# A change to a kernel

A Trainium2 kernel in raw Bass. Each change is traced through the code before it is run; then its result is given, and at the end why.

## The inputs

From the reference program:

~~~python
D_MODEL = 1024
BATCH = 1
SEQ = 1024
DEPTH = 2
DEC_BATCH = 1
DEC_SEQ = 32
PAST_LEN = 512
CHUNK = 64
ROPE_THETA = 10000.0
EPS = 1e-6
NEG_BIG = -1e30
LB_FLOOR = 1e-20
H_A = 6
DA = 32
DV_A = 64
H_B = 5
D_B = 64
H_I = 4
D_I = 64
TOPK_MAX = 256
H_C = 5
DK_C = 64
DV_C = 64
MIX = H_A * DV_A + H_B * D_B + H_C * DV_C
D_FF = 2816
CONV_W = 3
QB_A = 128
QB_B = CHUNK
IN_SIZES = (H_A * 2 * DA, H_A * 2 * DA, H_A * DV_A,
            H_B * D_B, H_B * D_B, H_B * D_B,
            H_I * D_I, D_I, H_I,
            H_C * DK_C, H_C * DK_C, H_C * DV_C, H_C * DV_C)
W_IN = int(sum(IN_SIZES))
IN_OFFSETS = tuple(int(o) for o in np.cumsum(IN_SIZES)[:-1])
kernel_name = "hymba_style_diff_dsa_hgrn2_streaming_step"
F32 = jnp.float32
_drawn_inputs = setup_inputs
def setup_inputs(seed: int = 0) -> dict:
    key = jax.random.key(seed)
    ks = jax.random.split(key, 25)
    def nrm(k, shape, scale):
        return scale * jax.random.normal(k, shape, F32)
    return {
        "x_prompt": nrm(ks[0], (BATCH, SEQ, D_MODEL), 1.0),
        "x_sample": nrm(ks[1], (DEC_BATCH, DEC_SEQ, D_MODEL), 1.0),
        "cache_a_k": nrm(ks[2], (DEPTH, DEC_BATCH, PAST_LEN, H_A, 2 * DA), 1.0),
        "cache_a_v": nrm(ks[3], (DEPTH, DEC_BATCH, PAST_LEN, H_A, DV_A), 1.0),
        "cache_b_k": nrm(ks[4], (DEPTH, DEC_BATCH, PAST_LEN, H_B, D_B), 1.0),
        "cache_b_v": nrm(ks[5], (DEPTH, DEC_BATCH, PAST_LEN, H_B, D_B), 1.0),
        "cache_b_kidx": nrm(ks[6], (DEPTH, DEC_BATCH, PAST_LEN, D_I), 1.0),
        "state_c": nrm(ks[7], (DEPTH, DEC_BATCH, H_C, DK_C, DV_C), 0.3),
        "state_ffn_conv": nrm(ks[8], (DEPTH, DEC_BATCH, CONV_W - 1, D_FF), 1.0),
        "norm1": 1.0 + nrm(ks[9], (DEPTH, D_MODEL), 0.02),
        "w_in": nrm(ks[10], (DEPTH, D_MODEL, W_IN), D_MODEL ** -0.5),
        "lam_q1": nrm(ks[11], (DEPTH, DA), 0.1),
        "lam_k1": nrm(ks[12], (DEPTH, DA), 0.1),
        "lam_q2": nrm(ks[13], (DEPTH, DA), 0.1),
        "lam_k2": nrm(ks[14], (DEPTH, DA), 0.1),
        "a_norm": 1.0 + nrm(ks[15], (DEPTH, DV_A), 0.02),
        "c_lower": nrm(ks[16], (DEPTH, H_C * DK_C), 0.1),
        "c_norm": 1.0 + nrm(ks[17], (DEPTH, DV_C), 0.02),
        "w_out": nrm(ks[18], (DEPTH, MIX, D_MODEL), 0.5 * MIX ** -0.5),
        "norm2": 1.0 + nrm(ks[19], (DEPTH, D_MODEL), 0.02),
        "ffn_up": nrm(ks[20], (DEPTH, D_MODEL, 2 * D_FF), D_MODEL ** -0.5),
        "ffn_conv_w": nrm(ks[21], (DEPTH, CONV_W, D_FF), CONV_W ** -0.5),
        "ffn_conv_b": nrm(ks[22], (DEPTH, D_FF), 0.01),
        "ffn_down": nrm(ks[23], (DEPTH, D_FF, D_MODEL), 0.5 * D_FF ** -0.5),
        "final_norm": 1.0 + nrm(ks[24], (D_MODEL,), 0.02),
    }
def setup_inputs(seed=0):
    import zlib
    import numpy as np
    out = dict(_drawn_inputs(seed))
    spreads = {}
    factors = {'state_c': 3.891,
     'lam_q2': 3.852,
     'lam_k2': 5.946,
     'a_norm': 7.896,
     'c_norm': 24.656,
     'norm2': 2.79,
     'ffn_conv_b': 8.0,
     'final_norm': 8.109,
     'cache_b_k': 2.905}
    for name, (base, spread) in spreads.items():
        noise = np.random.default_rng([zlib.crc32(name.encode()), seed]).standard_normal(out[name].shape)
        drawn = base * np.exp(spread * noise) if base else spread * noise
        out[name] = jnp.asarray(drawn.astype(out[name].dtype))
    for name, factor in factors.items():
        out[name] = (out[name] * factor).astype(out[name].dtype)
    return out
~~~

## The kernel

This version passes the check below. Parts that the changes do not touch are left out, as marked.

~~~python
import concourse.bass as bass
from concourse import mybir
from contextlib import ExitStack
F32 = mybir.dt.float32
ALU = mybir.AluOpType
ACT = mybir.ActivationFunctionType
AX = mybir.AxisListType.X
P = 128
L, DM, TP, TS, PAST = 2, 1024, 1024, 32, 512
T = TP + TS
NJ, JW = 3, 352
KD = DM // P
HA, HB, HC, HI, D = 6, 5, 5, 4, 64
DFF = 2816
NF = DFF // P
NT = TP // P
# ... lines 17 to 19 left out
TOP_P, TOP_S = 256, (PAST + TS) // 4
# ... lines 21 to 25 left out
UNITS = [(i * P, P, (i + 1) * P) for i in range(NT)] + [(TP, TS, PAST + TS)]
NU = len(UNITS)
KEY0 = [0] * NT + [TP]
VT0 = [0] * NT + [NT]
GROUPS = [[list(range(a, min(a + 4, -(-nk // P)))) for a in range(0, -(-nk // P), 4)] for _, _, nk in UNITS]
GEND = [sum(len(g) for g in GROUPS[:i + 1]) for i in range(NU)]
NG = GEND[-1]
BOFF = [sum(u[2] for u in UNITS[:i]) for i in range(NU)]
NBIAS = sum(u[2] for u in UNITS)
# ... lines 35 to 38 left out
class Signal:
    every = []
    def __init__(self, ctx, nc, name, per=1):
        self.sem, self.per = ctx.enter_context(nc.semaphore(name)), per
        Signal.every.append(self)
    def at(self, n, k=None):
        return (n + 3) * self.per if k is None else (n + 2) * self.per + k
class Chain:
    def __init__(self, eng, sem, base=0):
        self.eng, self.sem, self.base, self.n = eng, sem, base, 0
# ... lines 49 to 65 left out
def build(nc, io):
    ctx = ExitStack()
    Signal.every = []
    with ctx:
        made = []
        def sb(c, name, shape):
            made.append(name)
            again = made.count(name) - 1
            return c.enter_context(nc.sbuf_tensor(name + str(again) * bool(again), shape, F32))
        def sem(name):
            return ctx.enter_context(nc.semaphore(name))
        def sig(name, per=1):
            return Signal(ctx, nc, name, per)
        ident = sb(ctx, "ident", [P, P])
# ... lines 80 to 93 left out
        PS = ctx.enter_context(nc.psum_tensor("PS", [P, 8, 512], F32))
        projT, projN = io["projT"], io["projN"]
        s_const, s_x = sem("s_const"), sem("s_x")
        HOLD[:] = [sem("waits_passed")]
        s_chain_setup, s_lowexp = sem("s_chain_setup"), sem("s_lowexp")
        s_par, s_lam, s_lamexp, s_chain_lam = sem("s_par"), sem("s_lam"), sem("s_lamexp"), sem("s_chain_lam")
        norm_sq, norm_used, norm_sum = sig("norm_sq", 8), sig("norm_used", 8), sig("norm_sum", 3)
        norm_root, norm_inv, norm_step = sig("norm_root"), sig("norm_inv"), sem("norm_step")
        pw_in = [sig("pw_in0", 16 * 10), sig("pw_in1", 16 * 9)]
        pt_mm, pt_ev = sig("pt_mm", 3), sig("pt_ev", 3)
        pt_swap, pt_sin, pt_cos, pt_sum = sig("pt_swap", 3), sig("pt_sin", 3), sig("pt_cos"), sig("pt_sum")
        pt_out = [sig("pt_out0", 16), sig("pt_out1", 16)]
        rope_in = sem("rope_in")
        pn_in = [sig("pn_in0", 16), sig("pn_in1", 16)]
        pn_mm, pn_ev = sig("pn_mm", 9), sig("pn_ev", 9)
        pn_out = [sig("pn_out0", 32), sig("pn_out1", 32)]
        ix_in, ix_dots, ix_relu, ix_acc = sem("ix_in"), sig("ix_dots", 28), sig("ix_relu", 28), sig("ix_acc", 28)
        ix_step, ix_pick = sem("ix_step"), sem("ix_pick")
        att = {}
        for g, maps in (("a", 2), ("b", 1)):
            att[g] = dict(
# ... lines 115 to 121 stand in the diff
        c_att, c_attd, c_attc = sig("c_att", NU), sig("c_attd", NU), sig("c_attc", NU)
        c_o, c_su, c_s, c_tail = sig("c_o", NU), sig("c_su", NU), sig("c_s", NU), sig("c_tail")
        c_out = [sig("c_out0", 16), sig("c_out1", 16)]
        c_abs, c_dstep = sem("c_abs"), sem("c_dstep")
        mg_in, mg_sq, mg_ss, mg_root, mg_silu = sem("mg_in"), sem("mg_sq"), sem("mg_ss"), sem("mg_root"), sem("mg_silu")
        mg_step, mg_cat, mg_tr, mg_ev = sem("mg_step"), sem("mg_cat"), sig("mg_tr", 18), sig("mg_ev", 18)
        sig_add = {}
        for g in ("wo", "wd"):
            sig_add[g] = dict(inn=[sig(f"{g}_in0", 16), sig(f"{g}_in1", 16)], mm=sig(f"{g}_mm", 3), add=sig(f"{g}_add", 3))
        up_in = [sig("up_in0", 16), sig("up_in1", 16)]
        up_a, up_g, up_ev, up_conv = sig("up_a", 3), sig("up_g", 3), sig("up_ev", 3), sig("up_conv")
        up_silu, up_mul, up_step, up_zero = sig("up_silu"), sig("up_mul", 3), sem("up_step"), sem("up_zero")
        up_tail = sem("up_tail")
        s_y, s_yout = sem("s_y"), sem("s_yout")
        with nc.Block() as block:
            consts = [(ident, "ident"), (ones, "ones"), (swapA, "swapA"), (swapB, "swapB"), (lmask, "lmask"),
                      (bmask, "bmask"), (fgain, "fgain"), (clow, "clow")]
            @block.sync
            def _(sp):
                for t, name in consts:
# ... lines 142 to 151 left out
            def _(act):
                act.wait_ge(s_chain_setup, 3)
                nc.scalar.activation(lower[:], lower[:], ACT.Exp).then_inc(s_lowexp, 1)
            @block.vector
            def _(dve):
# ... lines 157 to 161 left out
                step(nc.vector.tensor_tensor(lower[:], clow[:], mx.unsqueeze(1).to_broadcast([D, L, HC]), ALU.subtract))
                dve.wait_ge(s_lowexp, 1)
                step(nc.vector.tensor_tensor(sm, lower[:, 0, :], lower[:, 1, :], ALU.add))
                step(nc.vector.reciprocal(mx, sm))
                step(nc.vector.tensor_tensor(lbf[:], lower[:], mx.unsqueeze(1).to_broadcast([D, L, HC]), ALU.mult))
                step(nc.vector.tensor_tensor(lower[:, 0, :], lbf[:, 0, :], lbf[:, 0, :], ALU.subtract))
                step(nc.vector.tensor_tensor(sm, lbf[:, 0, :], lbf[:, 1, :], ALU.add))
                step(nc.vector.tensor_tensor(lower[:, 1, :], sm, lbf[:, 0, :], ALU.subtract))
                step(nc.vector.tensor_scalar(omlb[:], lower[:], -1.0, 1.0, ALU.mult, ALU.add))
                step(nc.vector.tensor_scalar(lbf[:], lower[:], 1e-20, None, ALU.max))
        def rms_norm(n, gain, dst, extra=None):
            with ExitStack() as c:
                sq = sb(c, "sq", [P, 2, T])
                inv = sb(c, "inv", [P, T])
                with nc.Block() as block:
                    @block.scalar
                    def _(act):
# ... lines 179 to 182 left out
                        nc.scalar.activation(inv[:].rearrange("p (j w) -> p j w", j=NJ), PS[:, 0:NJ, 0:JW], ACT.Sqrt,
                                             bias=epst[:], scale=1.0 / DM).then_inc(norm_root.sem, 1)
                    @block.tensor
                    def _(pe):
                        for k in range(KD):
                            pe.wait_ge(norm_sq.sem, norm_sq.at(n, k + 1))
                            for j in range(NJ):
                                mm = nc.tensor.matmul(PS[:, j, 0:JW], ones[:], sq[:, k % 2, cols(j)],
# ... lines 191 to 197 left out
                    def _(dve):
                        dve.wait_ge(norm_root.sem, norm_root.at(n))
                        nc.vector.reciprocal(inv[:], inv[:]).then_inc(norm_inv.sem, 1)
                        dve.wait_ge(norm_inv.sem, norm_inv.at(n))
                        for k in range(KD):
                            nc.vector.scalar_tensor_tensor(dst[:, k, :], xT[:, k, :], gain[:, k:k + 1], inv[:],
                                                           ALU.mult, ALU.mult).then_inc(norm_step, 1)
                    if extra:
                        extra(block)
        def load_params(l):
            with nc.Block() as block:
                @block.sync
                def _(sp):
                    sp.dma_start(par[:], io["params"][bass.ds(l, 1)].rearrange("o p c -> p (o c)")).then_inc(s_par, 16)
# ... lines 212 to 214 left out
                def _(act):
                    act.wait_ge(s_lam, l + 1)
                    nc.scalar.activation(par[:, P_LAM:P_LAM + 2], par[:, P_LAM:P_LAM + 2], ACT.Exp).then_inc(s_lamexp, 1)
                @block.vector
                def _(dve):
# ... lines 220 to 223 left out
                    step(nc.vector.tensor_tensor(par[:, P_LAM:P_LAM + 32], lam[:, 0, 0, :], lam[:, 0, 1, :], ALU.mult))
                    step(nc.vector.tensor_tensor(par[:, P_LAM + 32:P_LAM + 64], lam[:, 1, 0, :], lam[:, 1, 1, :], ALU.mult))
# ... lines 226 to 231 left out
        def project_features(l, xn):
            with ExitStack() as c:
# ... lines 234 to 238 left out
                with nc.Block() as block:
# ... lines 240 to 293 left out
                    def _(dve):
                        dve.wait_ge(rope_in, l * 64 + 64)
                        hold(dve)
                        def rope(n, s, k, t, swap, rows):
                            N, R = l * NPT + n, l * 14 + n
                            dve.wait_ge(pt_out[s].sem, pt_out[s].at(l * (10 - s) + k - 1))
                            for j in range(NJ):
                                dve.wait_ge(pt_swap.sem, pt_swap.at(R, j + 1))
                                nc.vector.tensor_tensor(out[:rows, s, cols(j)], PS[:rows, 6 + j % 2, 0:JW],
                                                        tab[:rows, t + 1, cols(j)], ALU.mult).then_inc(pt_sin.sem, 1)
# ... lines 304 to 327 left out
        def project_tokens(l, xn):
            with ExitStack() as c:
                w = sb(c, "nw", [P, 2, KD, CW])
                out = sb(c, "nout", [P, 2, NT + 1, CW])
                with nc.Block() as block:
# ... lines 333 to 341 left out
                    def _(pe):
                        def chunk(n, s, k):
                            N = l * NC4 + n
                            pe.wait_ge(pn_in[s].sem, pn_in[s].at(l * 2 + k))
                            for i in range(NU):
                                q0, nq, _ = UNITS[i]
# ... lines 348 to 354 left out
                    def _(act):
                        def evac(n, s, k):
# ... lines 357 to 367 left out
                            act.dma_start(rows[:, TP:T, :].rearrange("a p c -> p (a c)"),
                                           out[:TS, s, NT, :]).then_inc(pn_out[s].sem, 16)
# ... lines 370 to 373 left out
        def index_scores(l, bias):
# ... lines 375 to 377 left out
            with ExitStack() as c:
# ... lines 379 to 381 left out
                rl = sb(c, "rl", [P, 2, TP])
                work = sb(c, "work", [P, TP])
                top = sb(c, "top", [P, 8])
                nload = 6
                with nc.Block() as block:
                    @block.sync
                    def _(sp):
                        pt = projT[bass.ds(l, 1)]
                        pn = projN[bass.ds(l, 1), :, C_IW:C_IW + HI]
                        for dst, src in (
                                (iq[:], pt[:, R_IQ:R_IQ + HI * D, :].rearrange("a (h p) t -> p (a h) t", p=D)),
                                (ik[:, 0:TP], pt[:, R_IK:R_IK + D, 0:TP].rearrange("a p t -> p (a t)")),
                                (ik[:, TP + PAST:], pt[:, R_IK:R_IK + D, TP:T].rearrange("a p t -> p (a t)")),
                                (ik[:, TP:TP + PAST], io["kidx"][bass.ds(l, 1)].rearrange("a p t -> p (a t)")),
                                (iw[:, 0:NT, :], pn[:, 0:TP, :].rearrange("a (i p) c -> p (a i) c", p=P)),
                                (iw[:TS, NT, :], pn[:, TP:T, :].rearrange("a p c -> p (a c)"))):
                            sp.dma_start(dst, src).then_inc(ix_in, 16)
# ... lines 399 to 401 left out
                    def _(pe):
                        pe.wait_ge(ix_in, (l + 1) * 16 * nload)
                        for y, i in enumerate(units):
                            q0, nq, nk = UNITS[i]
                            for h in range(HI):
                                pe.wait_ge(ix_relu.sem, ix_relu.at(l, 4 * y + h - 1))
                                hold(pe)
                                for a in range(0, nk, 512):
                                    b = min(nk, a + 512)
                                    mm = nc.tensor.matmul(PS[:nq, 2 * (h % 2) + a // 512, 0:b - a], iq[:, h, q0:q0 + nq],
# ... lines 412 to 414 left out
                    def _(act):
                        for y, i in enumerate(units):
                            q0, nq, nk = UNITS[i]
                            for h in range(HI):
                                act.wait_ge(ix_dots.sem, ix_dots.at(l, 4 * y + h + 1))
                                act.wait_ge(ix_acc.sem, ix_acc.at(l, 4 * y + h - 1))
                                src = PS[:nq, 2 * (h % 2):2 * (h % 2) + 2, :].rearrange("p b w -> p (b w)")[:, 0:nk]
                                nc.scalar.activation(rl[:nq, h % 2, 0:nk], src, ACT.Relu, scale=D ** -0.5)\
                                    .then_inc(ix_relu.sem, 1)
                    @block.vector
                    def _(dve):
# ... lines 426 to 428 left out
                        nc.vector.tensor_scalar(iw[:, 0:NT, :], iw[:, 0:NT, :], HI ** -0.5, None, ALU.mult)
                        step(nc.vector.tensor_scalar(iw[:TS, NT, :], iw[:TS, NT, :], HI ** -0.5, None, ALU.mult))
                        for i in range(2):
                            step(nc.vector.memset(bias[:, BOFF[i]:BOFF[i + 1]], 0.0))
                            nc.vector.memset(bias[0:64, BOFF[i + 1] - 64:BOFF[i + 1]], 8 * NEG)
                        done = 0
                        for y, i in enumerate(units):
                            q0, nq, nk = UNITS[i]
                            wk = work[:nq, 0:nk]
                            for h in range(HI):
                                dve.wait_ge(ix_relu.sem, ix_relu.at(l, 4 * y + h + 1))
                                if h == 0:
                                    nc.vector.tensor_scalar(wk, rl[:nq, 0, 0:nk], iw[:nq, i, 0:1], None, ALU.mult)\
                                        .then_inc(ix_acc.sem, 1)
                                else:
                                    dve.wait_ge(ix_acc.sem, ix_acc.at(l, 4 * y + h))
                                    nc.vector.scalar_tensor_tensor(wk, rl[:nq, h % 2, 0:nk], iw[:nq, i, h:h + 1], wk,
                                                                   ALU.mult, ALU.add).then_inc(ix_acc.sem, 1)
                            dve.wait_ge(ix_acc.sem, ix_acc.at(l, 4 * y + 4))
                            if i < NT:
                                step(nc.vector.memset(work[0:64, nk - 64:nk], NEG))
# ... lines 450 to 453 left out
                                nc.vector.match_replace(wk, top[:nq, :], wk, SENTINEL).then_inc(ix_pick, 1)
                                dve.wait_ge(ix_pick, base + 2)
                                hold(dve)
                            r = rounds[y]
                            hold(dve)
                            with dve.Fori(0, r // 4) as it:
                                for z in range(4):
                                    pick(it * 8 + l * total + (done + 2 * z))
                            for z in range(r // 4 * 4, r):
                                pick(l * total + done + 2 * z)
                            done += 2 * r
                            step(nc.vector.tensor_scalar(bias[:nq, BOFF[i]:BOFF[i] + nk], wk, SENTINEL, 8 * NEG,
                                                         ALU.not_equal, ALU.mult))
                        assert step.n == isteps
                        hold(dve)
        def attention(l, g, heads, maps, cat, col0, bias=None):
            S = att[g]
            hw = D // maps
            scale = hw ** -0.5
# ... lines 473 to 485 stand in the diff
                ngm = sb(c, f"{g}ngm", [P, NU, maps])
                sums = sb(c, f"{g}sums", [P, NU, maps])
                rs = sb(c, f"{g}rs", [P, NU, maps])
                def bank(i, m):
                    return 2 * (m if maps == 2 else i % 2)
                def scores_of(i, m):
                    b = bank(i, m)
                    return PS[:UNITS[i][1], b:b + 2, :].rearrange("p b w -> p (b w)")[:, 0:UNITS[i][2]]
                with nc.Block() as block:
                    @block.sync
                    def _(sp):
                        def load(h, s, k):
                            n = l * heads + h
                            sp.wait_ge(S["pv"].sem, S["pv"].at(n - 2))
                            pt_ = projT[bass.ds(l, 1)]
                            pn = projN[bass.ds(l, 1), :, bass.ds(h * D + cv, D)]
                            rows = lambda r: pt_[:, bass.ds(h * D + r, D), :].rearrange("a p t -> p (a t)")
                            for dst, src in (
                                    (q[:, s, :], rows(rq)),
                                    (kb[:, s, 0:TP], rows(rk)[:, 0:TP]),
                                    (kb[:, s, TP + PAST:], rows(rk)[:, TP:T]),
                                    (kb[:, s, TP:TP + PAST], io[g + "k"][bass.ds(l, 1), bass.ds(h, 1)].rearrange("a b p t -> p (a b t)")),
                                    (v[:, s, 0:NT, :], pn[:, 0:TP, :].rearrange("a (i p) c -> p (a i) c", p=P)),
                                    (v[:, s, NT:NT + 4, :], io[g + "v"][bass.ds(l, 1), bass.ds(h, 1)].rearrange("a b p i c -> p (a b i) c")),
                                    (v[:TS, s, NT + 4, :], pn[:, TP:T, :].rearrange("a p c -> p (a c)"))):
                                sp.dma_start(dst, src).then_inc(S["inn"][s].sem, 16)
                        in_pairs(sp, 0, heads, load)
                    @block.tensor
                    def _(pe):
                        def head(h, s, k):
                            n = l * heads + h
                            pe.wait_ge(S["inn"][s].sem, S["inn"][s].at(l * ((heads + 1 - s) // 2) + k))
                            def score(i):
                                q0, nq, nk = UNITS[i]
                                for m in range(maps):
                                    if maps == 2:
                                        pe.wait_ge(S["exp"].sem, S["exp"].at(n, 2 * i + m - 1))
                                    else:
                                        pe.wait_ge(S["negmax"].sem, S["negmax"].at(n, done_before[i]))
                                    hold(pe)
                                    r = slice(hw * m, hw * (m + 1))
                                    for a in range(0, nk, 512):
                                        b = min(nk, a + 512)
                                        mm = nc.tensor.matmul(PS[:nq, bank(i, m) + a // 512, 0:b - a], q[r, s, q0:q0 + nq],
                                                              kb[r, s, KEY0[i] + a:KEY0[i] + b], start=True, stop=True)
                                    mm.then_inc(S["scores"].sem, 1)
                            def turn(i):
                                q0, nq, nk = UNITS[i]
                                pe.wait_ge(S["comb" if g == "a" else "exp"].sem, S["comb" if g == "a" else "exp"].at(n, i + 1))
                                g0 = GEND[i] - len(GROUPS[i])
                                for z, grp in enumerate(GROUPS[i]):
                                    pe.wait_ge(S["ptc"].sem, S["ptc"].at(n, g0 + z - 1))
                                    hold(pe)
# ... lines 539 to 549 stand in the diff
                                for kt in range(last + 1):
                                    kw = min(P, nk - kt * P)
# ... lines 552 to 562 stand in the diff
                        def head(h, s, k):
                            n = l * heads + h
                            def expo(i):
                                q0, nq, nk = UNITS[i]
                                for m in range(maps):
# ... lines 568 to 575 stand in the diff
                                q0, nq, nk = UNITS[i]
                                g0 = GEND[i] - len(GROUPS[i])
                                act.wait_ge(S["pv"].sem, S["pv"].at(n, done_before[i]))
                                for z, grp in enumerate(GROUPS[i]):
                                    act.wait_ge(S["tr"].sem, S["tr"].at(n, g0 + z + 1))
                                    kw = min(P, nk - grp[0] * P)
# ... lines 582 to 592 stand in the diff
                        def head(h, s, k):
                            n = l * heads + h
                            step = Chain(dve, S["step"], n * steps)
                            def maxima(i):
                                q0, nq, nk = UNITS[i]
                                for m in range(maps):
                                    dve.wait_ge(S["scores"].sem, S["scores"].at(n, maps * i + m + 1))
                                    if g == "a":
                                        sc = scores_of(i, m)
                                        if i < NT:
                                            b = bank(i, m) * 512 + nk - 64
                                            step(nc.vector.memset(PS[0:64, b // 512, b % 512:b % 512 + 64], NEG))
                                        step(nc.vector.tensor_reduce(mx[:nq, i, m:m + 1], sc, AX, ALU.max))
                                        nc.vector.tensor_scalar(ngm[:nq, i, m:m + 1], mx[:nq, i, m:m + 1], -scale, None, ALU.mult)\
                                            .then_inc(S["negmax"].sem, 1)
                                    else:
# ... lines 609 to 615 stand in the diff
                            def combine(i):
                                q0, nq, nk = UNITS[i]
# ... lines 618 to 649 stand in the diff
            with ExitStack() as c:
                zq = sb(c, "zq", [D, 2, T])
                zf = sb(c, "zf", [D, 2, T])
                v = sb(c, "cv", [P, 2, NU, D])
                s0 = sb(c, "s0", [D, 2, D])
                sout = sb(c, "sout", [D, 2, 2, D])
                eq = sb(c, "eq", [D, T])
                ef = sb(c, "ef", [D, T])
                sg = sb(c, "sg", [D, T])
                x2 = sb(c, "x2", [D, T])
                kk_ = sb(c, "ck", [D, T])
                b = sb(c, "cb", [D, T])
                e = sb(c, "ce", [D, 2, T])
                qL = sb(c, "qL", [D, 7, T])
                kL = sb(c, "kL", [D, 7, T])
                qe = sb(c, "qe", [D, T])
                kd = sb(c, "kd", [D, T])
                ebl = sb(c, "ebl", [D, NU])
                lc = sb(c, "lc", [D, 2, HC])
                lh = sb(c, "lh", [D, 2])
# ... lines 670 to 673 left out
                at_ = sb(c, "at", [P, 2, P])
# ... lines 675 to 677 left out
                def span(item):
                    return TP if item in (2, 3) else T
                with nc.Block() as block:
                    @block.sync
                    def _(sp):
                        def load(h, s, k):
# ... lines 684 to 686 left out
                            pt_ = projT[bass.ds(l, 1)]
                            pn = projN[bass.ds(l, 1), :, bass.ds(h * D + C_CI, D)]
                            rows = lambda r: pt_[:, bass.ds(h * D + r, D), :].rearrange("a p t -> p (a t)")
                            for dst, src in (
                                    (zq[:, s, :], rows(R_CQ)), (zf[:, s, :], rows(R_CF)),
                                    (v[:, s, 0:NT, :], pn[:, 0:TP, :].rearrange("a (i p) c -> p (a i) c", p=P)),
                                    (v[:TS, s, NT, :], pn[:, TP:T, :].rearrange("a p c -> p (a c)")),
                                    (s0[:, s, :], io["s0"][bass.ds(l, 1), bass.ds(h, 1)].rearrange("a b p c -> p (a b c)"))):
                                sp.dma_start(dst, src).then_inc(c_in[s].sem, 16)
                        in_pairs(sp, 0, HC, load)
                    @block.scalar
                    def _(act):
                        def head(h, s, k):
# ... lines 700 to 702 left out
                            nc.scalar.activation(eq[:], zq[:, s, :], ACT.Exp, scale=-1.0).then_inc(c_gate.sem, 1)
                            act.wait_ge(c_km.sem, c_km.at(n - 1))
                            nc.scalar.activation(ef[:], zf[:, s, :], ACT.Exp, scale=-1.0).then_inc(c_gate.sem, 1)
# ... lines 706 to 710 left out
                            nc.scalar.activation(ebl[:, 0:NT], b[:, 0:TP].rearrange("p (i w) -> p i w", w=P)[:, :, P - 1], ACT.Exp)
                            nc.scalar.activation(ebl[:, NT:NU], b[:, T - 1:T], ACT.Exp).then_inc(c_last.sem, 1)
                            for item in range(10):
# ... lines 714 to 716 left out
                                if item == 0:
                                    act.wait_ge(c_km.sem, c_km.at(n - 1))
                                    nc.scalar.activation(buf, b[:], ACT.Exp).then_inc(c_e.sem, 1)
                                elif item in (1, 8, 9):
                                    nc.scalar.activation(buf, buf, ACT.Exp).then_inc(c_e.sem, 1)
                                else:
                                    nc.scalar.activation(buf, buf, ACT.Abs).then_inc(c_abs, 1)
                                    act.wait_ge(c_abs, n * 6 + (item - 1))
                                    nc.scalar.activation(buf, buf, ACT.Exp, scale=-1.0).then_inc(c_e.sem, 1)
                            for t in range(NU):
# ... lines 727 to 729 left out
                                w = UNITS[t][1]
                                src = PS[:, t % 2, :]
                                if t < NT:
                                    nc.scalar.activation(at_[0:64, t % 2, 64:128], src[0:64, 0:64], ACT.Copy)
                                    nc.scalar.activation(at_[0:32, t % 2, 32:64], src[0:32, 64:96], ACT.Copy)
                                    nc.scalar.activation(at_[64:96, t % 2, 96:128], src[64:96, 64:96], ACT.Copy)
                                nc.scalar.activation(kdT[:w, t % 2, :], PS[:w, 2 + t % 2, 0:D], ACT.Copy).then_inc(c_attc.sem, 1)
                            act.wait_ge(c_s.sem, c_s.at(n))
                            act.dma_start(io["stateC"][bass.ds(l, 1), bass.ds(h, 1)].rearrange("a b p m c -> p (a b m) c"),
# ... lines 739 to 744 left out
                    def _(pool):
                        def head(h, s, k):
                            n = l * HC + h
                            pool.wait_ge(c_inv.sem, c_inv.at(n))
                            nc.gpsimd.tensor_tensor(eq[:], zq[:, s, :], eq[:], ALU.mult).then_inc(c_q.sem, 1)
# ... lines 750 to 752 left out
                            for item in range(10):
# ... lines 754 to 757 left out
                                dst = qe[:] if item == 0 else qL[:, item - 2, 0:w]
                                nc.gpsimd.tensor_tensor(dst, eq[:, 0:w], e[:, item % 2, 0:w], ALU.mult).then_inc(c_qm.sem, 1)
                        in_pairs(pool, 0, HC, head)
                    @block.vector
                    def _(dve):
# ... lines 763 to 765 left out
                        def head(h, s, k):
# ... lines 767 to 771 left out
                            nc.vector.reciprocal(eq[:], eq[:]).then_inc(c_inv.sem, 1)
# ... lines 773 to 781 left out
                            for t in range(NU):
                                q0, w, _ = UNITS[t]
# ... lines 784 to 807 left out
                            def kmul(item):
# ... lines 809 to 812 left out
                                dst = kd[:] if item == 1 else kL[:, min(item, 8) - 2, 0:w]
                                nc.vector.tensor_tensor(dst, kk_[:, 0:w], e[:, item % 2, 0:w], ALU.mult).then_inc(c_km.sem, 1)
# ... lines 815 to 822 left out
                            for t in range(NU):
# ... lines 824 to 838 left out
                                src = st[:, t % 2, :] if t < NT else s0[:, s, :]
                                dst = st[:, (t + 1) % 2, :] if t < NT - 1 else sout[:, s, t - NT + 1, :]
                                nc.vector.scalar_tensor_tensor(dst, src, ebl[:, t:t + 1], PS[:D, 6 + t % 2, 0:D],
                                                               ALU.mult, ALU.add).then_inc(c_s.sem, 1)
                            dve.wait_ge(c_o.sem, c_o.at(n))
                            oc = cat[:, :, bass.ds(h * D + col0, D)]
                            nc.vector.tensor_copy(oc[:, 0:NT, :], PS[:, 4, :].rearrange("p (i d) -> p i d", d=D))
                            nc.vector.tensor_copy(oc[:TS, NT, :], PS[:TS, 5, 0:D]).then_inc(c_tail.sem, 1)
# ... lines 847 to 849 left out
                    def _(pe):
                        def head(h, s, k):
# ... lines 852 to 855 left out
                            def products(t):
                                q0, w, _ = UNITS[t]
# ... lines 858 to 869 left out
                                nc.tensor.transpose(PS[:w, 2 + t % 2, 0:D], kd[:, q0:q0 + w], ident[:D, :D]).then_inc(c_att.sem, 1)
                            def outputs(t):
                                q0, w, _ = UNITS[t]
# ... lines 873 to 883 left out
                                dst = PS[:, 4, t * D:(t + 1) * D] if t < NT else PS[:TS, 5, 0:D]
# ... lines 885 to 894 left out
        def merge(l, cat, catT):
            with ExitStack() as c:
# ... lines 897 to 900 left out
                with nc.Block() as block:
                    @block.sync
                    def _(sp):
                        pn = projN[bass.ds(l, 1), :, C_CG:C_CG + HC * D]
                        sp.dma_start(cg[:, 0:NT, :], pn[:, 0:TP, :].rearrange("a (i p) c -> p (a i) c", p=P)).then_inc(mg_in, 16)
                        sp.dma_start(cg[:TS, NT, :], pn[:, TP:T, :].rearrange("a p c -> p (a c)")).then_inc(mg_in, 16)
# ... lines 907 to 909 left out
                    def _(act):
                        for g, nh, c0, pg in groups:
# ... lines 912 to 914 left out
                            nc.scalar.activation(sq[:TS, NT, 0:nh * D], cat[:TS, NT, c0:c0 + nh * D], ACT.Square).then_inc(mg_sq, 1)
# ... lines 916 to 922 left out
                        nc.scalar.activation(cg[:TS, NT, :], cg[:TS, NT, :], ACT.Silu).then_inc(mg_silu, 1)
                        for i in range(NU):
                            w = UNITS[i][1]
                            for z in range(2):
                                g = 2 * i + z
                                act.wait_ge(mg_tr.sem, mg_tr.at(l, g + 1))
                                src = PS[:, g % 8, :].rearrange("p (k w) -> p k w", w=P)[:, :, 0:w]
# ... lines 930 to 932 left out
                    def _(dve):
                        msteps = 6 + 3 * NU
                        step = Chain(dve, mg_step, l * msteps)
                        for g, nh, c0, pg in groups:
# ... lines 937 to 939 left out
                            nc.vector.tensor_reduce(ss[:TS, g, NT, 0:nh], sqh[:TS, NT], AX, ALU.add).then_inc(mg_ss, 1)
# ... lines 941 to 961 left out
                    def _(pe):
                        for i in range(NU):
                            q0, w, _ = UNITS[i]
# ... lines 965 to 974 left out
        def project_add(l, g, kt, src):
            S = sig_add[g]
            with ExitStack() as c:
                w = sb(c, g, [P, 2, kt, P])
                with nc.Block() as block:
                    @block.sync
                    def _(sp):
                        def load(n, s, k):
                            sp.wait_ge(S["mm"].sem, S["mm"].at(l * KD + n - 2))
                            sp.dma_start(w[:, s, :, :], io[g][bass.ds(l, 1), bass.ds(n, 1)]
                                         .rearrange("a b p (k c) -> p (a b k) c", c=P)).then_inc(S["inn"][s].sem, 16)
                        in_pairs(sp, 0, KD, load)
                    @block.tensor
                    def _(pe):
                        def tile(n, s, k):
                            N = l * KD + n
                            pe.wait_ge(S["inn"][s].sem, S["inn"][s].at(l * (KD // 2) + k))
                            for j in range(NJ):
                                pe.wait_ge(S["add"].sem, S["add"].at(N - 2, j + 1))
# ... lines 994 to 996 left out
                                mm.then_inc(S["mm"].sem, 1)
                        in_pairs(pe, 0, KD, tile)
                    @block.vector
                    def _(dve):
                        def tile(n, s, k):
                            N = l * KD + n
                            for j in range(NJ):
                                dve.wait_ge(S["mm"].sem, S["mm"].at(N, j + 1))
                                x = xT[:, bass.ds(n, 1), cols(j)].rearrange("p a t -> p (a t)")
                                nc.vector.tensor_tensor(x, PS[:, 3 * s + j, 0:JW], x, ALU.add).then_inc(S["add"].sem, 1)
                        in_pairs(dve, 0, KD, tile)
        def ffn_up(l, xn, hT):
            AW = T + 4
            CVW = AW - 2
            with ExitStack() as c:
# ... lines 1012 to 1015 left out
                tail = sb(c, "utail", [P, NF, 4])
                pieces = {0: [(0, 2, JW)], 1: [(JW, JW + 2, JW)],
                          2: [(2 * JW, 2 * JW + 2, TP - 2 * JW), (TP, TP + 4, TS)]}
                with nc.Block() as block:
                    @block.sync
                    def _(sp):
# ... lines 1022 to 1027 left out
                        sp.dma_start(io["tails"][bass.ds(l, 1)].rearrange("a p f c -> p (a f) c"), tail[:]).then_inc(up_tail, 16)
# ... lines 1029 to 1057 left out
                    def _(dve):
# ... lines 1059 to 1062 left out
                        def tile(n, s, k):
# ... lines 1064 to 1073 left out
                            nc.vector.scalar_tensor_tensor(cv[:, s, :], a[:, s, 0:AW - 2], cw[:, s, 0:1], cv[:, s, :],
                                                           ALU.mult, ALU.add).then_inc(up_conv.sem, 1)
# ... lines 1076 to 1084 left out
        with nc.Fori(0, L) as l:
# ... lines 1086 to 1091 left out
            with ExitStack() as c:
                cat = sb(c, "cat", [P, NU, DM])
                with ExitStack() as cb_:
                    bias = sb(cb_, "bias", [P, NBIAS])
# ... lines 1096 to 1116 left out
def kernel(**inputs):
# ... lines 1118 to 1137 left out
    def table(width):
        inv = (10000.0 ** (-np.arange(0, width, 2, dtype=np.float32).astype(np.float64) / width)).astype(np.float32)
# ... lines 1140 to 1181 left out
    def group(t0, t1, m):
        rows = lambda r0, h: pT[:, r0:r0 + h * D, t0:t1].reshape(L, h, D, t1 - t0).transpose(0, 3, 1, 2)[:, None]
        vals = lambda c0, h: pN[:, t0:t1, c0:c0 + h * D].reshape(L, 1, t1 - t0, h, D)
        tail = tl[:, :, :, 2 * m:2 * m + 2].transpose(0, 3, 2, 1).reshape(L, 1, 2, DFF)
# ... lines 1186 to 1188 left out
~~~

## The check

Each version is built for the chip and then run in the instruction-level simulator with its race detector on. The run must end, and the outputs must be finite and agree with the reference within bounds. A version can fail by a data race, a semaphore race, a deadlock, NaN or inf, wrong values, a read of memory that it has not written, or a refusal by the build. The simulator fills memory that was never written with NaN and refuses most reads of bytes that still belong to an earlier tile.

## Change 1, to the kernel above

~~~diff
--- before.py
+++ after.py
@@ -115,7 +115,7 @@
                 inn=[sig(f"{g}_in0", 16 * 7), sig(f"{g}_in1", 16 * 7)], scores=sig(f"{g}_scores", NU * maps),
                 negmax=sig(f"{g}_negmax", NU * maps), exp=sig(f"{g}_exp", NU * maps),
                 comb=sig(f"{g}_comb", NU), tr=sig(f"{g}_tr", NG), ptc=sig(f"{g}_ptc", NG),
-                pv=sig(f"{g}_pv", NU), tail=sig(f"{g}_tail"), step=sem(f"{g}_step"))
+                pv=sig(f"{g}_pv", NU), inv=sig(f"{g}_inv", NU), out=sig(f"{g}_out", NU), step=sem(f"{g}_step"))
         c_in = [sig("c_in0", 16 * 5), sig("c_in1", 16 * 5)]
         c_gate, c_inv, c_q, c_x, c_ln = sig("c_gate", 2), sig("c_inv"), sig("c_q"), sig("c_x"), sig("c_ln")
         c_d, c_e, c_qm, c_km, c_last = sig("c_d", 10), sig("c_e", 10), sig("c_qm", 8), sig("c_km", 8), sig("c_last")
@@ -473,13 +473,15 @@
             rq, rk, cv = (R_AQ, R_AK, C_AV) if g == "a" else (R_BQ, R_BK, C_BV)
             prev = {0: 0, 1: -1}
             done_before = [prev.get(i, i - 1) for i in range(NU)]
-            gdone = [0, GEND[7] - NG] + [GEND[i - 2] for i in range(2, NU)]
-            steps = 2 * NT + 2 * NU + 3 * NU if g == "a" else NU + 2
+            wb = 2 if g == "a" else 3
+            last_in_slot = [i - wb if i >= wb else max(z for z in range(NU) if z % wb == i) - NU for i in range(NU)]
+            gdone = [GEND[z] if z >= 0 else GEND[z + NU] - NG for z in last_in_slot]
+            steps = 2 * NT + 2 * NU + 3 * NU if g == "a" else NU
             with ExitStack() as c:
                 q = sb(c, f"{g}q", [D, 2, T])
                 kb = sb(c, f"{g}k", [D, 2, T + PAST])
                 v = sb(c, f"{g}v", [P, 2, NT + 5, D])
-                pm = sb(c, f"{g}p", [P, 2, maps, TP])
+                pm = sb(c, f"{g}p", [P, wb, maps, TP])
                 cb = sb(c, f"{g}c", [P, 2, TP]) if g == "a" else pm[:, :, 0, :]
                 pt = sb(c, f"{g}pt", [P, 2, NT, P])
                 mx = sb(c, f"{g}mx", [P, NU, maps])
@@ -539,11 +541,10 @@
                                     for kt in grp:
                                         kw = min(P, nk - kt * P)
                                         mm = nc.tensor.transpose(PS[:kw, 4 + (g0 + z) % 2, (kt % 4) * P:(kt % 4) * P + nq],
-                                                                 cb[:nq, i % 2, kt * P:kt * P + kw], ident[:nq, :nq])
+                                                                 cb[:nq, i % wb, kt * P:kt * P + kw], ident[:nq, :nq])
                                     mm.then_inc(S["tr"].sem, 1)
                                 pe.wait_ge(S["ptc"].sem, S["ptc"].at(n, GEND[i]))
-                                if i == 0:
-                                    pe.wait_ge(S["tail"].sem, S["tail"].at(n - 1))
+                                pe.wait_ge(S["out"].sem, S["out"].at(n - 1, i + 1))
                                 hold(pe)
                                 last = -(-nk // P) - 1
                                 dst = PS[:nq, 6, i * D:(i + 1) * D] if i < NT else PS[:nq, 7, 0:D]
@@ -552,11 +553,11 @@
                                     mm = nc.tensor.matmul(dst, pt[:kw, i % 2, kt, 0:nq], v[:kw, s, VT0[i] + kt, :],
                                                           start=(kt == 0), stop=(kt == last))
                                 mm.then_inc(S["pv"].sem, 1)
-                            score(0)
-                            for i in range(1, NU):
-                                score(i)
-                                turn(i - 1)
-                            turn(NU - 1)
+                            for i in range(NU + 2):
+                                if i < NU:
+                                    score(i)
+                                if i >= 2:
+                                    turn(i - 2)
                         in_pairs(pe, 0, heads, head)
                     @block.scalar
                     def _(act):
@@ -568,8 +569,10 @@
                                     act.wait_ge(S["negmax"].sem, S["negmax"].at(n, maps * i + m + 1))
                                     if maps == 2:
                                         act.wait_ge(S["comb"].sem, S["comb"].at(n, done_before[i]))
-                                    src = scores_of(i, m) if maps == 2 else pm[:nq, i % 2, 0, 0:nk]
-                                    nc.scalar.activation(pm[:nq, i % 2, m, 0:nk], src, ACT.Exp, bias=ngm[:nq, i, m:m + 1],
+                                    else:
+                                        act.wait_ge(S["inv"].sem, S["inv"].at(n - 1, i + 1))
+                                    src = scores_of(i, m) if maps == 2 else pm[:nq, i % wb, 0, 0:nk]
+                                    nc.scalar.activation(pm[:nq, i % wb, m, 0:nk], src, ACT.Exp, bias=ngm[:nq, i, m:m + 1],
                                                          scale=scale if maps == 2 else 1.0,
                                                          accum_out=sums[:nq, i, m:m + 1]).then_inc(S["exp"].sem, 1)
                             def copies(i):
@@ -582,11 +585,23 @@
                                     src = PS[:kw, 4 + (g0 + z) % 2, 0:len(grp) * P].rearrange("p (t w) -> p t w", w=P)
                                     nc.scalar.activation(pt[:kw, i % 2, grp[0]:grp[-1] + 1, 0:nq], src[:, :, 0:nq], ACT.Copy)\
                                         .then_inc(S["ptc"].sem, 1)
-                            expo(0)
-                            for i in range(1, NU):
-                                expo(i)
-                                copies(i - 1)
-                            copies(NU - 1)
+                            def output(i):
+                                q0, nq, nk = UNITS[i]
+                                act.wait_ge(S["pv"].sem, S["pv"].at(n, i + 1))
+                                o = PS[:nq, 6, i * D:(i + 1) * D] if i < NT else PS[:nq, 7, 0:D]
+                                by = 1.0
+                                if g == "b":
+                                    act.wait_ge(S["inv"].sem, S["inv"].at(n, i + 1))
+                                    by = rs[:nq, i, 0:1]
+                                nc.scalar.activation(cat[:nq, i, bass.ds(h * D + col0, D)], o, ACT.Copy, scale=by)\
+                                    .then_inc(S["out"].sem, 1)
+                            for i in range(NU + 3):
+                                if i < NU:
+                                    expo(i)
+                                if 2 <= i < NU + 2:
+                                    copies(i - 2)
+                                if i >= 3:
+                                    output(i - 3)
                         in_pairs(act, 0, heads, head)
                     @block.vector
                     def _(dve):
@@ -609,7 +624,7 @@
                                         dve.wait_ge(S["tr"].sem, S["tr"].at(n, gdone[i]))
                                         hold(dve)
                                         step(nc.vector.tensor_tensor_reduce(
-                                            out=pm[:nq, i % 2, 0, 0:nk], in0=scores_of(i, 0), in1=bias[:nq, BOFF[i]:BOFF[i] + nk],
+                                            out=pm[:nq, i % wb, 0, 0:nk], in0=scores_of(i, 0), in1=bias[:nq, BOFF[i]:BOFF[i] + nk],
                                             scale=scale, scalar=-3.4e38, op0=ALU.add, op1=ALU.max, accum_out=mx[:nq, i, 0:1]))
                                         nc.vector.tensor_scalar(ngm[:nq, i, 0:1], mx[:nq, i, 0:1], -1.0, None, ALU.mult)\
                                             .then_inc(S["negmax"].sem, 1)
@@ -618,32 +633,23 @@
                                 dve.wait_ge(S["exp"].sem, S["exp"].at(n, 2 * i + 2))
                                 step(nc.vector.reciprocal(rs[:nq, i, :], sums[:nq, i, :]))
                                 step(nc.vector.tensor_tensor(rs[:nq, i, 1:2], rs[:nq, i, 1:2], neglam[:nq, :], ALU.mult))
-                                step(nc.vector.tensor_scalar(pm[:nq, i % 2, 1, 0:nk], pm[:nq, i % 2, 1, 0:nk], rs[:nq, i, 1:2],
+                                step(nc.vector.tensor_scalar(pm[:nq, i % wb, 1, 0:nk], pm[:nq, i % wb, 1, 0:nk], rs[:nq, i, 1:2],
                                                              None, ALU.mult))
                                 dve.wait_ge(S["tr"].sem, S["tr"].at(n, gdone[i]))
-                                nc.vector.scalar_tensor_tensor(cb[:nq, i % 2, 0:nk], pm[:nq, i % 2, 0, 0:nk], rs[:nq, i, 0:1],
-                                                               pm[:nq, i % 2, 1, 0:nk], ALU.mult, ALU.add)\
+                                nc.vector.scalar_tensor_tensor(cb[:nq, i % wb, 0:nk], pm[:nq, i % wb, 0, 0:nk], rs[:nq, i, 0:1],
+                                                               pm[:nq, i % wb, 1, 0:nk], ALU.mult, ALU.add)\
                                     .then_inc(S["comb"].sem, 1)
+                            def invert(i):
+                                q0, nq, nk = UNITS[i]
+                                dve.wait_ge(S["exp"].sem, S["exp"].at(n, i + 1))
+                                dve.wait_ge(S["out"].sem, S["out"].at(n - 1, i + 1))
+                                nc.vector.reciprocal(rs[:nq, i, :], sums[:nq, i, :]).then_inc(S["inv"].sem, 1)
+                            finish = combine if g == "a" else invert
                             maxima(0)
                             for i in range(1, NU):
                                 maxima(i)
-                                if g == "a":
-                                    combine(i - 1)
-                            if g == "a":
-                                combine(NU - 1)
-                            dve.wait_ge(S["pv"].sem, S["pv"].at(n))
-                            o = PS[:, 6, :].rearrange("p (i d) -> p i d", d=D)
-                            oc = cat[:, :, bass.ds(h * D + col0, D)]
-                            if g == "a":
-                                nc.vector.tensor_copy(oc[:, 0:NT, :], o)
-                                nc.vector.tensor_copy(oc[:TS, NT, :], PS[:TS, 7, 0:D]).then_inc(S["tail"].sem, 1)
-                            else:
-                                dve.wait_ge(S["exp"].sem, S["exp"].at(n))
-                                step(nc.vector.reciprocal(rs[:, 0:NT, 0], sums[:, 0:NT, 0]))
-                                step(nc.vector.reciprocal(rs[:TS, NT, :], sums[:TS, NT, :]))
-                                nc.vector.tensor_tensor(oc[:, 0:NT, :], o, rs[:, 0:NT, :].to_broadcast([P, NT, D]), ALU.mult)
-                                nc.vector.tensor_scalar(oc[:TS, NT, :], PS[:TS, 7, 0:D], rs[:TS, NT, :], None, ALU.mult)\
-                                    .then_inc(S["tail"].sem, 1)
+                                finish(i - 1)
+                            finish(NU - 1)
                             assert step.n == steps
                         in_pairs(dve, 0, heads, head)
         def hgrn(l, cat, col0):
~~~

### Trace

1. The hunks, in order.
   - Signals: `tail` goes; `inv` and `out` (NU each) come, for both groups.
   - Constants: `wb` is 2 for a and 3 for b. `gdone` is derived from `last_in_slot`, `steps` for b drops to NU, and `pm` gets `wb` slots.
   - PE `turn`: `cb` slot becomes `i % wb`. The `tail` wait becomes `out.at(n - 1, i + 1)`, ahead of the PV matmul into bank 6 or 7.
   - PE order: `turn` trails `score` by two units.
   - ACT `expo`: for b, a wait on `inv` of the previous head; slots become `% wb`.
   - ACT `output(i)`: new reads of bank 6 (columns i*64) or bank 7, writing `cat` and incrementing `out`. Copies trail by two, outputs by three.
   - DVE: slot indices change. `invert` writes `rs` for b. The end-of-head `pv.at(n)` wait and the copies out of banks 6 and 7 are removed.

2. Constants. NU = 9 and the group counts are 1,1,1,1,2,2,2,2,2, so GEND = 1,2,3,4,6,8,10,12,14 and NG = 14.
   - For a, `last_in_slot` starts -1, -2, giving `gdone` = 0, -2, 1, 2, ..., exactly the old list.
   - For b it starts -3, -2, -1, giving -4, -2, 0, then GEND[i-3]. These name units 6, 7 and 8 of the previous head, the last users of slots 0, 1 and 2.
   - For b, only `tensor_tensor_reduce` still uses `step`: 9 calls, and `steps` = 9. For a, 16 + 18 + 27 is unchanged. The assertion holds.

3. Does the deeper skew deadlock group a?
   - PE issues score 0, 1, 2, turn 0, score 3, turn 1. `score(2)` waits for exp counts 3 and 4, which are unit 1.
   - `expo(2)` needs comb 1. DVE produces it in `combine(0)`, which comes before `maxima(2)`.
   - `turn(0)` needs `copies(0)`, which ACT issues after `expo(2)`. That needs `maxima(2)`, already fed by `score(2)`.
   - `combine(2)` needs tr 1, from `turn(0)`, which precedes `score(3)`.
   - Middle trip: `combine(5)` waits for GEND[3] = 4. `turn(3)` is issued after `score(5)` and before `score(6)`, and `combine(5)` itself follows `maxima(6)`.
   - Tail: `turn(7)`, `turn(8)`, `copies(7)`, `copies(8)` and `output(8)` need only earlier work. No cycle.

4. The same question for group b.
   - `maxima(3)` waits for tr 1 from `turn(0)`, which stands before `score(3)` on PE. `turn(0)` needs exp 1 and `copies(0)`; the latter follows `expo(2)` and needs `maxima(2)`, which is earlier on DVE.
   - `output(i)` needs inv i+1. `invert(i)` follows `maxima(i+1)`, or ends the head for unit 8.
   - `invert(i)` needs `out` of head n-1, and `expo(i)` needs `inv` of head n-1. Both lie in the past. No cycle.

5. SBUF reuse.
   - `pm` slot i%3 is rewritten only after the transposes of unit i-3.
   - `sums[:, i]` in b is rewritten after `inv.at(n - 1, i + 1)`. `rs[:, i]` in b is rewritten after `out.at(n - 1, i + 1)`, which follows ACT's read of it as the scale.
   - In a, `sums` is guarded by the comb wait.
   - `pt` slot i%2 is guarded in `copies` by `pv` at `done_before[i]`, so unit i-2 has finished. These close by their own waits.

6. Legality and space. `output` is an ACTIVATE Copy from PSUM to SBUF with 1.0 or a `[nq, 1]` scale; the Trainium skill gives ACTIVATE per-partition pointer scales. `rs[:nq, i, 0:1]` is written by `invert` before the wait on `inv` passes. `pm` for b grows by 1024 * 4 = 4096 bytes per partition. The total cannot be formed from the printed lines, but b's buffers remain smaller than a's, which carries a 16 KiB `pm` and an 8 KiB `cb`.

7. Bank 6 across heads. `turn(0)` of head n+1 writes columns 0:64 of bank 6. Could `output(7)` of head n still be reading that bank? Before its PV, `turn(0)` waits for `ptc` from `copies(0)` of head n+1. ACT is strict FIFO and issues that copy after `output(8)` of head n. Moreover, `copies(0)` follows `expo(2)`, well after the old outputs. Bank 7 in the next head is guarded by `out.at(n - 1, 9)`. This boundary closes.

8. Bank 6 inside one head. The removed DVE block read bank 6 only after `dve.wait_ge(S["pv"].sem, S["pv"].at(n))`, when PE had finished all nine units. Now `output(i)` waits only for `pv.at(n, i + 1)`. What keeps PE out of bank 6 while ACT reads it?
   - Take i = 0. At trip 3 ACT issues `expo(3)`, `copies(1)`, `output(0)`. `output(0)` reads `PS[:128, 6, 0:64]` once one pv increment of this head has arrived.
   - PE, after `score(3)`, runs `turn(1)`. Its PV matmuls write `PS[:128, 6, 64:128]`. Their gates are `ptc.at(n, GEND[1])` = 2 and `out.at(n - 1, 2)`.
   - The first gate is released by `copies(1)`, the instruction just before `output(0)` on ACT. The second concerns the previous head.
   - So completion of `copies(1)` lets PE write bank 6 just as ACT goes on to read it. No wait places `output(0)` before PV(1), and `output(0)` does not wait for PV(1).

9. Do disjoint columns save it? The Trainium skill's PSUM page says a TensorE write and a ScalarE read of one bank and quadrant at once is a `PSUM_COLLISION`, measured even at disjoint columns. Both accesses span partitions 0-127, hence all four quadrants. A semaphore has to guard the bank, not the address.

10. Middle and last trips. At i = 3, `copies(4)` completes group count 6; PE then starts five PV matmuls into columns 256:320 while ACT reads 192:256. At i = 6, `copies(7)` releases PV(7) into 448:512 against a read of 384:448. At i = 7, PV(8) goes to bank 7, so that pair is clean. Seven of nine units per head carry the overlap, in both groups.

11. Other banks. Transposes alternate banks 4 and 5, guarded by `ptc` at g0+z-1. Score banks are guarded by exp in a and by negmax in b. These remain whole-bank protections, so bank 6 is the exception.

12. Weighing. Slots, counts, chain steps and cross-head waits close, and values by byte address would be right. The fault is the unordered pair of PV(i+1) writing bank 6 and `output(i)` reading it. It is met first in the first head of the first attention call, and the issue order makes an overlap very likely. The forecast is a PSUM bank conflict; the remaining doubt is whether the detector judges disjoint columns of one bank by bank or by bytes.

Verdict before the run: it fails with a data race (chance of passing: 36 in 100).

### Result

The version failed with a data race.

~~~text
PsumBankConflict: PSUM bank conflict (core 0): PE WRITE(PS) and the earlier Activation READ(PS) both use PSUM bank 6, partitions 0-31, and nothing orders them: the earlier instruction is Activation instruction #166 and engine PE is only synchronized with Activation instructions through #165.
Prior Instruction I-4401 : ACT Activation out=[dt.float32@cat_set:R[Activation_tmp_4399][[9216, 128], [1, 64]]] in=[dt.float32@PS_set+3072:[[4096, 128], [1, 64]], 0, dt.float32@brs_set:[[9, 128], [1, 1]], 0] func=ActivationFunctionType.Copy  update:S[b_out]++1
Current Instruction I-3594 :  PE Matmult out=[dt.float32@PS_set+3136:[[4096, 128], [1, 64]]] in=[dt.float32@bv_set:[[1664, 128], [1, 64]], dt.float32@bpt_set+1024:[[2048, 128], [1, 128]]] start_tensor_calc=True stop_tensor_calc=False tile_size=(128, 128) tile_position=(0, 0) 
~~~

## Trying a fix

Step 8 found it: `PS_set+3072` is `output(0)` reading bank 6, `PS_set+3136` is unit 1's PV, and #165 is likely `copies(1)`, with the read at #166. PV of unit i must wait for `output(i - 1)`; the replaced `out` wait counted only the previous head.

~~~diff
--- before.py
+++ after.py
@@ -545,5 +545,5 @@
                                     mm.then_inc(S["tr"].sem, 1)
                                 pe.wait_ge(S["ptc"].sem, S["ptc"].at(n, GEND[i]))
-                                pe.wait_ge(S["out"].sem, S["out"].at(n - 1, i + 1))
+                                pe.wait_ge(S["out"].sem, S["out"].at(n, i))
                                 hold(pe)
                                 last = -(-nk // P) - 1
~~~

`at(n, i)` includes every output of the previous head and the first i of this one, so PV and output alternate on bank 6 in both groups. The new risk is a deadlock, but ACT reaches `output(i - 1)` directly after `copies(i)`, whose transposes precede the wait, and `invert(i - 1)` needs only earlier scores and transposes. No buffer grows. The remaining doubt is a later fault hidden by this first stop, in lines not printed. Chance of passing: 88 in 100.

The patched version passed the check.

The run passed, which confirms that ordering PV(i) behind `output(i - 1)` is enough for the check; the patched version was not run on a chip. The patch cures the fault and gives up the overlap of a PV with the previous unit's output. Calling `output(i - 3)` before `copies(i - 2)` is another place, untested. The forecast's "needs only earlier scores and transposes" is false: `invert` also waits on `exp` and the previous head's `out`.

## Why change 1 failed

The deciding rule, from the Trainium skill's PSUM page, is that two engines must be ordered per bank and quadrant, disjoint columns included. In the kernel before the change, DVE read bank 6 only after `S["pv"].at(n)`, and `tail` held the next head's PV matmuls. The page measured `PSUM_COLLISION` and wrong read data for such overlaps, so a chip is exposed too; this kernel on a chip is not run.

The trace in hindsight. The forecast of the trace was right. Step 8 decided it, and step 9 supplied the bank rule; both hold. Recounted: GEND 1,2,3,4,6,8,10,12,14; seven pairs per head, i = 0 to 6; PV(8) goes to bank 7.

The result settles step 12's doubt whether the detector judges "by bank or by bytes": by bank and partitions. Group a's like pair was not reported, as the run stopped in group b; the patched line serves both groups, and the patched version passed.

Step 6's space comparison counted only the buffers allocated in `attention` and left out `bias` (NBIAS = 5152, so 20608 bytes per partition), which group b also reads; the build accepted the space all the same. The runs showed no second fault.

To carry over. When one copy-out after all matmuls is split into per-unit reads, check that a wait or a chain of waits orders each read against every other unit's matmul into the same PSUM bank and quadrant, even at disjoint columns; a wait on the previous head's read does not order them.
